# Redivision of Vector and GpSimd work before the first FFN: weight low halves and depthwise-convolution taps

A Trainium2 kernel in raw Bass, reviewed for correctness before it was run.

## The reference

~~~python
import jax, jax.numpy as jnp
from jax import lax
import numpy as np
D_MODEL = 2048
BATCH = 1
SEQ = 256
DEPTH = 2
CHUNK = 64
HEAD_DIM = 64
N_Q_HEADS = 16
N_KV_HEADS = 2
GQA_GROUP = N_Q_HEADS // N_KV_HEADS
ATTN_WIDTH = N_Q_HEADS * HEAD_DIM
KV_WIDTH = N_KV_HEADS * HEAD_DIM
WINDOW = 128
WINDOW_CHUNKS = WINDOW // CHUNK
CONV_CH = D_MODEL - ATTN_WIDTH
CONV_WIDTH = 31
SHORT_CONV_WIDTH = 3
SHORT_CONV_CH = D_MODEL
EVEN_IN = 2 * CONV_CH + ATTN_WIDTH + 2 * KV_WIDTH
ODD_IN = 3 * SHORT_CONV_CH
D_FF = -(-8 * D_MODEL // (3 * 256)) * 256
N_EVEN = (DEPTH + 1) // 2
N_ODD = DEPTH // 2
RMS_EPS = 1e-6
LN_EPS = 1e-5
MASK_VALUE = -1e30
kernel_name = 'hybrid_conformer_swa_shortconv_encoder'
def rms_norm(x, g):
    x32 = x.astype(jnp.float32)
    y = x32 * lax.rsqrt(jnp.mean(x32 * x32, axis=-1, keepdims=True) + RMS_EPS)
    return (y * g.astype(jnp.float32)).astype(x.dtype)
def layer_norm(x, g, b):
    x32 = x.astype(jnp.float32)
    mu = jnp.mean(x32, axis=-1, keepdims=True)
    xc = x32 - mu
    var = jnp.mean(xc * xc, axis=-1, keepdims=True)
    y = xc * lax.rsqrt(var + LN_EPS) * g.astype(jnp.float32) + b.astype(jnp.float32)
    return y.astype(x.dtype)
def causal_depthwise_conv(x, w):
    k, c = w.shape
    return lax.conv_general_dilated(
        x, w[:, None, :].astype(x.dtype), window_strides=(1,), padding=[(k - 1, 0)],
        dimension_numbers=('NWC', 'WIO', 'NWC'), feature_group_count=c)
def alibi_slopes():
    return jnp.exp2(-8.0 * jnp.arange(1, N_Q_HEADS + 1, dtype=jnp.float32) / N_Q_HEADS)
def banded_sink_attention(q, k, v, sinks):
    b, t = q.shape[0], q.shape[1]
    nc = t // CHUNK
    pad = WINDOW - CHUNK
    qc = q.reshape(b, nc, CHUNK, N_KV_HEADS, GQA_GROUP, HEAD_DIM)
    kp = jnp.pad(k, ((0, 0), (pad, 0), (0, 0), (0, 0))).reshape(b, nc + WINDOW_CHUNKS - 1, CHUNK, N_KV_HEADS, HEAD_DIM)
    vp = jnp.pad(v, ((0, 0), (pad, 0), (0, 0), (0, 0))).reshape(b, nc + WINDOW_CHUNKS - 1, CHUNK, N_KV_HEADS, HEAD_DIM)
    kb = jnp.concatenate([kp[:, i:i + nc] for i in range(WINDOW_CHUNKS)], axis=2)
    vb = jnp.concatenate([vp[:, i:i + nc] for i in range(WINDOW_CHUNKS)], axis=2)
    scale = HEAD_DIM ** -0.5
    scores = jnp.einsum('bcqkgd,bcskd->bckgqs', qc, kb).astype(jnp.float32) * scale
    dist = jnp.abs(pad + jnp.arange(CHUNK)[:, None] - jnp.arange(WINDOW)[None, :]).astype(jnp.float32)
    alibi = (-alibi_slopes()[:, None, None] * dist[None]).reshape(N_KV_HEADS, GQA_GROUP, CHUNK, WINDOW)
    key_pos = jnp.arange(nc)[:, None] * CHUNK - pad + jnp.arange(WINDOW)[None, :]
    valid = (key_pos >= 0)[None, :, None, None, None, :]
    scores = jnp.where(valid, scores + alibi, MASK_VALUE)
    sink = sinks.astype(jnp.float32).reshape(N_KV_HEADS, GQA_GROUP)[None, None, :, :, None, None]
    sink_col = jnp.broadcast_to(sink, scores.shape[:-1] + (1,))
    probs = jax.nn.softmax(jnp.concatenate([scores, sink_col], axis=-1), axis=-1)[..., :-1]
    out = jnp.einsum('bckgqs,bcskd->bcqkgd', probs.astype(v.dtype), vb)
    return out.reshape(b, t, ATTN_WIDTH)
def conv_attention_mixer(h, w_in, w_out, dw_w, dw_b, ln_g, ln_b, qn_g, kn_g, sinks):
    b, t, _ = h.shape
    z = h @ w_in
    s1 = CONV_CH
    s2 = 2 * CONV_CH
    s3 = s2 + ATTN_WIDTH
    s4 = s3 + KV_WIDTH
    a, gate, q, k, v = jnp.split(z, [s1, s2, s3, s4], axis=-1)
    u = a * jax.nn.sigmoid(gate)
    u = causal_depthwise_conv(u, dw_w) + dw_b
    u = jax.nn.silu(layer_norm(u, ln_g, ln_b))
    q = rms_norm(q.reshape(b, t, N_Q_HEADS, HEAD_DIM), qn_g)
    k = rms_norm(k.reshape(b, t, N_KV_HEADS, HEAD_DIM), kn_g)
    v = v.reshape(b, t, N_KV_HEADS, HEAD_DIM)
    o = banded_sink_attention(q, k, v, sinks)
    return jnp.concatenate([u, o], axis=-1) @ w_out
def short_conv_mixer(h, w_in, conv_w, w_out):
    bg, cg, u = jnp.split(h @ w_in, 3, axis=-1)
    y = bg * causal_depthwise_conv(cg * u, conv_w)
    return y @ w_out
def swiglu_ffn(h, w_gate, w_up, w_down):
    return (jax.nn.silu(h @ w_gate) * (h @ w_up)) @ w_down
def setup_inputs(seed: int = 0) -> dict:
    key = jax.random.key(seed)
    ks = jax.random.split(key, 20)
    f32 = jnp.float32
    res_scale = (2.0 * DEPTH) ** -0.5
    def nrm(k, shape, s):
        return jax.random.normal(k, shape, f32) * s
    return {
        'x': jax.random.normal(ks[0], (BATCH, SEQ, D_MODEL), f32),
        'mix_norm_g': 1.0 + nrm(ks[1], (DEPTH, D_MODEL), 0.02),
        'ffn_norm_g': 1.0 + nrm(ks[2], (DEPTH, D_MODEL), 0.02),
        'hy_w_in': nrm(ks[3], (N_EVEN, D_MODEL, EVEN_IN), D_MODEL ** -0.5),
        'hy_w_out': nrm(ks[4], (N_EVEN, D_MODEL, D_MODEL), D_MODEL ** -0.5 * res_scale),
        'conv_dw_w': nrm(ks[5], (N_EVEN, CONV_WIDTH, CONV_CH), CONV_WIDTH ** -0.5),
        'conv_dw_b': nrm(ks[6], (N_EVEN, CONV_CH), 0.02),
        'conv_ln_g': 1.0 + nrm(ks[7], (N_EVEN, CONV_CH), 0.02),
        'conv_ln_b': nrm(ks[8], (N_EVEN, CONV_CH), 0.02),
        'q_norm_g': 1.0 + nrm(ks[9], (N_EVEN, HEAD_DIM), 0.02),
        'k_norm_g': 1.0 + nrm(ks[10], (N_EVEN, HEAD_DIM), 0.02),
        'attn_sinks': nrm(ks[11], (N_EVEN, N_Q_HEADS), 1.0),
        'sc_w_in': nrm(ks[12], (N_ODD, D_MODEL, ODD_IN), D_MODEL ** -0.5),
        'sc_conv_w': nrm(ks[13], (N_ODD, SHORT_CONV_WIDTH, SHORT_CONV_CH), SHORT_CONV_WIDTH ** -0.5),
        'sc_w_out': nrm(ks[14], (N_ODD, SHORT_CONV_CH, D_MODEL), SHORT_CONV_CH ** -0.5 * res_scale),
        'ffn_w_gate': nrm(ks[15], (DEPTH, D_MODEL, D_FF), D_MODEL ** -0.5),
        'ffn_w_up': nrm(ks[16], (DEPTH, D_MODEL, D_FF), D_MODEL ** -0.5),
        'ffn_w_down': nrm(ks[17], (DEPTH, D_FF, D_MODEL), D_FF ** -0.5 * res_scale),
    }
def reference(x, mix_norm_g, ffn_norm_g, hy_w_in, hy_w_out, conv_dw_w, conv_dw_b, conv_ln_g,
              conv_ln_b, q_norm_g, k_norm_g, attn_sinks, sc_w_in, sc_conv_w, sc_w_out,
              ffn_w_gate, ffn_w_up, ffn_w_down):
    for layer in range(DEPTH):
        h = rms_norm(x, mix_norm_g[layer])
        i = layer // 2
        if layer % 2 == 0:
            x = x + conv_attention_mixer(h, hy_w_in[i], hy_w_out[i], conv_dw_w[i], conv_dw_b[i],
                                         conv_ln_g[i], conv_ln_b[i], q_norm_g[i], k_norm_g[i],
                                         attn_sinks[i])
        else:
            x = x + short_conv_mixer(h, sc_w_in[i], sc_conv_w[i], sc_w_out[i])
        h = rms_norm(x, ffn_norm_g[layer])
        x = x + swiglu_ffn(h, ffn_w_gate[layer], ffn_w_up[layer], ffn_w_down[layer])
    return x
_drawn_inputs = setup_inputs
def setup_inputs(seed=0):
    import zlib
    import numpy as np
    out = dict(_drawn_inputs(seed))
    spreads = {}
    factors = {'mix_norm_g': 3.378,
     'ffn_norm_g': 4.727,
     'conv_dw_b': 4.867,
     'conv_ln_g': 8.0,
     'conv_ln_b': 8.0,
     'q_norm_g': 8.0,
     'k_norm_g': 8.0,
     'attn_sinks': 3.106}
    for name, (base, spread) in spreads.items():
        noise = np.random.default_rng([zlib.crc32(name.encode()), seed]).standard_normal(out[name].shape)
        drawn = base * np.exp(spread * noise) if base else spread * noise
        out[name] = __import__('jax').numpy.asarray(drawn.astype(out[name].dtype))
    for name, factor in factors.items():
        out[name] = (out[name] * factor).astype(out[name].dtype)
    return out
~~~

## The kernel before

This version passed the check below.

Parts that the change does not touch are left out, as marked.

~~~python
from contextlib import ExitStack
import concourse.bass as bass
from concourse import mybir
F32 = mybir.dt.float32
F32R = mybir.dt.float32r
ALU = mybir.AluOpType
ACT = mybir.ActivationFunctionType
AX_X = mybir.AxisListType.X
P = 128
NB = 512
RING = 4
SLOT_K = 2
HB = NB // 2
HALF_K = 2 * SLOT_K
PRODUCTS = 8
SK = 3
UNIT_OPS = 17
PRODUCT_PLACES = {0: 0, 1: 1, 3: 0, 5: 3, 6: 0, 9: 2, 12: 3}
MADE = {3: 1, 6: 2, 9: 3, 12: 4}
REST_K = ((3, 7), (8, 9), (10, 11), (12, 13), (14, 15))
CHUNKS = ((0, 3), (3, 7), (7, 11))
RMS_EPS = 1e-6
LN_EPS = 1e-5
def ds(start, size):
    return bass.ds(start, size)
class Plan:
    def __init__(self):
        self.slots = 0
        self.pair_uses = [0, 0, 0]
        self.jobs = {}
        self.groups = {}
        self.bank_uses = [0, 0]
        self.highs = {}
        self.lows = {}
        self.load_of = {}
        self.on_pool = {}
        self.low_count = {}
        self.lows_by = {True: 0, False: 0}
        self.units = {}
    def operand(self, loaded, on_pool):
        if loaded:
            self.load_of[self.slots] = len(self.load_of)
        self.on_pool[self.slots] = on_pool
        self.lows_by[on_pool] += 1
        self.low_count[self.slots] = self.lows_by[on_pool]
        self.slots += 1
    def unit(self, name):
        self.units[name] = (len(self.units), self.slots, list(self.pair_uses))
        for i in range(UNIT_OPS):
            self.operand(i not in PRODUCT_PLACES, False)
        self.pair_uses = [uses + 1 for uses in self.pair_uses]
    def job(self, name, pair, k_tiles, adds=False, slot_k=SLOT_K, on_vector=False):
        if adds:
            self.pair_uses[pair] -= 1
        self.jobs[name] = (self.slots, pair, self.pair_uses[pair])
        for _ in range(k_tiles // slot_k):
            self.operand(True, self.slots % 2 == 1 and not on_vector)
        self.pair_uses[pair] += 1
    def group(self, name, high=False, low=False):
        n = len(self.groups)
        self.groups[name] = (n, n % 2, self.bank_uses[n % 2])
        self.bank_uses[n % 2] += 1
        if high:
            self.split(name, low)
    def split(self, name, low=True):
        self.highs[name] = len(self.highs)
        if low:
            self.lows[name] = len(self.lows)
def encoder_kernel(nc, x_in, w_in, w_out, sc_in, sc_out, w_gate, w_up, w_down, cols_in, tables_in, out):
    SEQ, D = x_in.shape
    FF = w_gate.shape[2]
    DEPTH = w_gate.shape[0]
    TT = SEQ // P
    KD = D // P
    KF = FF // P
    NJ = D // NB
    NF = FF // NB
    BK = NB // P
    HD, HQ, HKV = 64, 16, 2
    GQ = HQ // HKV
    AW = HQ * HD
    CC = D - AW
    KC = CC // P
    TAPS = 31
    PAD = TAPS - 1
    KVW = HKV * HD
    assert TT == 2 and DEPTH == 2 and KVW == P and 2 * KVW == HB and CC == 2 * NB and AW == 2 * NB
    SD = KD // SLOT_K
    SN = KD // HALF_K
    SH = SD // 2
    KY = max(u1 - u0 for u0, u1 in CHUNKS) * BK
    assert CHUNKS[-1][1] == NF and KD == 16 and SK == 3
    MIXG, FFNG = 0, DEPTH * KD
    DWW = FFNG + DEPTH * KD
    DWB = DWW + KC * TAPS
    LNG = DWB + KC
    LNB = LNG + KC
    SCW = LNB + KC
    QG = SCW + 3 * KD
    KG = QG + HD
    SINK = KG + HD
    NCOLS = SINK + HQ
    plan = Plan()
    for b in range(NJ):
        for t in range(TT):
            plan.group(("x", 0, b, t), high=True, low=True)
    plan.job("g0", 1, KD)
    plan.job("a0", 0, KD)
    plan.job("kv", 1, KD, slot_k=HALF_K)
    plan.group(("u", 0, 0)), plan.group(("u", 0, 1))
    plan.job("q0", 0, KD)
    plan.group("kT")
    plan.job("q1", 1, KD)
    for h in range(2):
        plan.job(("g1", h), 0, KD, slot_k=HALF_K)
        plan.job(("a1", h), 1, KD, slot_k=HALF_K)
    OUT_ORDER = ((0, 0), (0, 1), (1, 0), (1, 1), (0, 2), (1, 2), (0, 3), (1, 3))
    for g, nb in OUT_ORDER:
        plan.job(("attn_out", g, nb), nb % 2, KC // 2, adds=(g == 1))
    P_GROUPS = (2, 4, 2, 4)
    P_BEFORE = (0, 2, 6, 8)
# ... lines 122 to 124 left out
    def plan_scores(hh):
        for r in range(4):
            plan.group(("sc", hh, r))
    def plan_probs(hh):
        for r in range(P_GROUPS[hh]):
            plan.group(("p", hh, r))
    def plan_heads(g):
        for t in range(TT):
            plan.group(("o", g, t), high=True)
    plan_queries(0), plan_scores(0), plan_scores(1), plan_probs(0), plan_probs(1)
    plan_queries(1), plan_scores(2), plan_heads(0)
    plan.group(("u1", 0))
    plan_scores(3), plan_probs(2), plan_probs(3)
    plan.group(("u1", 1))
    plan_heads(1)
    plan.group("mean")
    plan.group("var")
    for q in range(KC // 2):
        plan.split(("ln", q))
    OUT_PAIRS = (0, 1, 2, 0)
    for nb in range(NJ):
        plan.job(("conv_out", nb), OUT_PAIRS[nb], KD // 2, on_vector=(nb == 0))
    def plan_sums(norm):
        for t in range(TT):
            plan.group(("x", norm, 0, t), high=True, low=True)
        plan.split(("s3", norm))
        for t in range(TT):
            plan.group(("x", norm, 1, t), high=True, low=True)
        for name in ("s1", "s2", "s4"):
            plan.split((name, norm))
        for b in range(2, NJ):
            for t in range(TT):
                plan.group(("x", norm, b, t), high=True, low=True)
    plan_sums(1)
    def down_pairs(ch):
        return (2, 1, 2, 1 if ch == len(CHUNKS) - 1 else 0)
    def chunk_slots(ch):
        return 2 * (CHUNKS[ch][1] - CHUNKS[ch][0])
    def plan_ffn(layer):
        for ch, (u0, u1) in enumerate(CHUNKS):
            for i in range(u0, u1):
                plan.unit((layer, i))
                for t in range(TT):
                    plan.group(("y", layer, i, t), high=True)
            kf, pp = (u1 - u0 - 1) * BK, down_pairs(ch)
            plan.job(("down", layer, ch, 0), pp[0], kf)
            plan.job(("down", layer, ch, 1), pp[1], kf)
            plan.job(("end", layer, ch, 0), pp[0], BK, adds=True)
            plan.job(("end", layer, ch, 1), pp[1], BK, adds=True)
            plan.job(("down", layer, ch, 2), pp[2], kf + BK)
            plan.job(("down", layer, ch, 3), pp[3], kf + BK)
    plan_ffn(0)
    for b in range(NJ):
        for t in range(TT):
            plan.group(("x", 2, b, t), high=True, low=True)
    for j in range(NJ):
        plan.job(("cg", j), 0, KD)
        plan.job(("cu", j), 1, KD)
        plan.job(("bg", j), 2, KD)
        for t in range(TT):
            plan.group(("c", j, t))
        for t in range(TT):
            plan.group(("z", j, t), high=True, low=True)
    for nb in range(NJ):
        plan.job(("sc_out", nb), OUT_PAIRS[nb], KD)
    plan_sums(3)
    plan_ffn(1)
    JOB, GROUP, HIGH, LOW, SLOTS = plan.jobs, plan.groups, plan.highs, plan.lows, plan.slots
    UNIT_BASE = [o0 for _, o0, _ in plan.units.values()]
    UNIT_OF = {o0 + i: o0 for _, o0, _ in plan.units.values() for i in range(UNIT_OPS)}
    UNIT, LOAD, ON_POOL, LOW_COUNT = plan.units, plan.load_of, plan.on_pool, plan.low_count
    with ExitStack() as ctx:
        def sb(name, shape, dt=F32, stack=ctx):
            return stack.enter_context(nc.sbuf_tensor(name, shape, dt))
        def sem(name):
            return ctx.enter_context(nc.semaphore(name))
        xs = sb("xs", [P, TT, D])
        xT_hi = sb("xT_hi", [P, KD, SEQ], F32R)
        xT_lo = sb("xT_lo", [P, KD, SEQ], F32R)
        w_raw = sb("w_raw", [P, RING, SLOT_K, NB])
        w_hi = sb("w_hi", [P, RING, SK, NB], F32R)
        w_lo = sb("w_lo", [P, RING, SK, NB], F32R)
# ... lines 207 to 250 left out
            xS_hi = sb("xS_hi", [P, SK, SK, P], F32R, late)
            xS_lo = sb("xS_lo", [P, SK, SK, P], F32R, late)
            yT_hi = sb("yT_hi", [P, KY, SEQ], F32R, late)
            yT_lo = sb("yT_lo", [P, KY, SEQ], F32R, late)
            snap = sb("snap", [P, 4, NB], F32, late)
        with ExitStack() as late:
            late.enter_context(nc.sbuf_tensor("s_raw_too", [P, 4, SK, NB], F32))
            late.enter_context(nc.sbuf_tensor("xS_too", [P, 2, SK, SK, P], F32))
            zT_hi = sb("zT_hi", [P, KD, SEQ], F32R, late)
            zT_lo = sb("zT_lo", [P, KD, SEQ], F32R, late)
            bg_tok = sb("bg_tok", [P, TT, NB], F32, late)
            cT = sb("cT", [P, BK, 2 + SEQ], F32, late)
            zc = sb("zc", [P, BK, SEQ], F32, late)
        raw0 = gated[:, :, :].rearrange("p t (k n) -> p t k n", n=P)
        sums = mixed[:, :, :].rearrange("p t (k n) -> p t k n", n=P)
        ln_sq = q_tok[:, :, :].rearrange("p t (c k) -> p (t c) k", k=SEQ)
        probs = scaled[:, :, :, :].rearrange("p t k n -> p t (k n)")
        q_sq = mixed[:, :, :]
        ln_r, ln_t = junk[:, 0:SEQ], junk[:, SEQ:2 * SEQ]
        LATE_JOBS = [(name, h) for h in range(2) for name in ("g1", "a1")]
        SHARE = 24
        pool_taps = [(c, k) for k in range(TAPS) for c in (0, 1)] + [(4, k) for k in range(SHARE)]
        pool_taps += [(c, k) for k in range(SHARE, TAPS) for c in (4, KC - 1)]
        dve_taps = [(c, k) for k in range(TAPS) for c in (2, 3)]
        U0_TAPS = len(dve_taps)
        dve_taps += [(5, k) for k in range(TAPS)]
        U1_TAPS = len(dve_taps)
        dve_taps += [(c, k) for k in range(SHARE) for c in (6, 7)] + [(6, k) for k in range(SHARE, TAPS)]
        dve_taps += [(KC - 1, TAPS)]
        ALL_TAPS = len(dve_taps)
        acc_place = {2: 0, 3: 1, 5: 0, 6: 1, 7: 0}
        FIRST_TAP, SECOND_TAPS = JOB["kv"][0] + 5, JOB[("g1", 0)][0] + 13
        def products_by(s):
            first = max(0, min(2 * (s - FIRST_TAP + 1), 2 * TAPS))
            return first + max(0, min(2 * (s - SECOND_TAPS + 1), len(pool_taps) - 2 * TAPS))
        def starts_sum(c, k):
            return k == (SHARE if c == KC - 1 else 0)
        def pool_adds(n):
            return sum(not starts_sum(*step) for step in pool_taps[:n + 1])
        banks = [ctx.enter_context(nc.psum_tensor(f"pair{p}", [P, TT, NB], F32)) for p in range(3)]
        pairs = [[banks[p][:, t, :] for t in range(TT)] for p in range(3)]
        tbank = [ctx.enter_context(nc.psum_tensor(f"tbank{b}", [P, NB], F32)) for b in range(2)]
        conv_acc = pairs[2][0]
        heads_acc = pairs[2][1]
        x_loaded = [sem(f"x_loaded{b}") for b in range(NJ)]
        cols_loaded = sem("cols_loaded")
        tables_loaded = sem("tables_loaded")
        w_loaded = [sem(f"w_loaded{r}") for r in range(RING)]
        w_hi_ready = sem("w_hi_ready")
        w_lo_dve = sem("w_lo_dve")
        w_lo_pool = sem("w_lo_pool")
        s_loaded = [sem(f"s_loaded{p}") for p in range(4)]
        t_made = sem("t_made")
        snapped = sem("snapped")
        w_sum_ready = sem("w_sum_ready")
        u2_ready = sem("u2_ready")
# ... lines 307 to 349 left out
        def low_done(engine, o):
            engine.wait_ge(w_lo_pool if ON_POOL[o] else w_lo_dve, LOW_COUNT[o])
        def raw(o):
            if o in LOAD:
# ... lines 354 to 356 left out
        def tiles_of(o):
            return slice(0, SLOT_K if o in LOAD else SK)
        def bank4(b):
            return tbank[b][:, :].rearrange("p (k n) -> p k n", n=P)
        block = ctx.enter_context(nc.Block())
        @block.sync
        def _(sp):
# ... lines 364 to 377 left out
            def load_job(s0, w, k0, slots, start):
                view = w.rearrange("(k p) n -> p k n", p=P)[:, :, ds(start, NB)]
                for q in range(slots):
                    k = k0 + SLOT_K * q
                    place_free(s0 + q)
                    load_slot(s0 + q, view[:, k:k + SLOT_K, :])
            first = w_in.rearrange("(k p) n -> p k n", p=P)
            for b in range(NJ):
                sp.dma_start(xs[:, :, blk(b)],
                             x_in.rearrange("(t p) n -> p t n", p=P)[:, :, blk(b)]).then_inc(x_loaded[b], 16)
                load_slot(b, first[:, SLOT_K * b:SLOT_K * (b + 1), ds(CC, NB)])
            load_job(JOB["g0"][0] + NJ, w_in, SLOT_K * NJ, SD - NJ, CC)
            load_job(JOB["a0"][0], w_in, 0, SD, 0)
            load_narrow(JOB["kv"][0], w_in, 2 * CC + AW)
# ... lines 392 to 398 left out
            for nb in range(NJ):
                load_job(JOB[("conv_out", nb)][0], w_out, 0, SH, nb * NB)
            def ffn(layer):
                gates = w_gate[layer].rearrange("(k p) n -> p k n", p=P)
# ... lines 403 to 410 left out
                for ch, (u0, u1) in enumerate(CHUNKS):
# ... lines 412 to 437 left out
                    load_job(JOB[("down", layer, ch, 1)][0], w, k0, n - 2, NB)
                    load_job(JOB[("end", layer, ch, 0)][0], w, k0 + SLOT_K * (n - 2), 2, 0)
                    load_job(JOB[("end", layer, ch, 1)][0], w, k0 + SLOT_K * (n - 2), 2, NB)
                    load_job(JOB[("down", layer, ch, 2)][0], w, k0, n, 2 * NB)
                    load_job(JOB[("down", layer, ch, 3)][0], w, k0, n, 3 * NB)
# ... lines 443 to 451 left out
            for nb in range(NJ):
                _, pair, uses = JOB[("down", 1, len(CHUNKS) - 1, nb)]
                sp.wait_ge(pair_read[pair], uses + 1)
                sp.dma_start(out.rearrange("(t p) n -> p t n", p=P)[:, :, blk(nb)],
                             xs[:, :, blk(nb)]).then_inc(stored, 16)
            sp.wait_ge(stored, 16 * NJ)
        @block.gpsimd
        def _(pool):
            nc.gpsimd.memset(ones[:, :], 1.0 / CC).then_inc(ones_ready, 1)
            def low(o):
                at = (slice(None), o % RING, tiles_of(o))
                pool.wait_ge(w_hi_ready, o + 1)
                nc.gpsimd.tensor_tensor(w_lo[at], raw(o), w_hi[at].bitcast(F32), ALU.subtract).then_inc(w_lo_pool, 1)
            def add_taps(a, b):
                for n in range(a, min(b, len(pool_taps))):
                    c, k = pool_taps[n]
                    if starts_sum(c, k):
                        continue
                    pool.wait_ge(product_ready, n + 1)
                    if not starts_sum(c, k - 1):
                        pool.wait_ge(pool_tap_done, pool_adds(pool_taps.index((c, k - 1))))
                    nc.gpsimd.tensor_tensor(cv[:, c, :], products[:, n % PRODUCTS, :], cv[:, c, :],
                                            ALU.add).then_inc(pool_tap_done, 1)
            first_ffn = UNIT[(0, 0)][1]
            for s in range(1, first_ffn, 2):
                if ON_POOL[s]:
                    low(s)
                add_taps(products_by(s - 2), products_by(s))
            for o in range(first_ffn, SLOTS):
                if ON_POOL[o]:
                    low(o)
        @block.tensor
        def _(pe):
            def slots(job, q0, q1, hi, lo, k0=0, last=None, adds=False):
                s0, pair, uses = JOB[job]
                last = q1 if last is None else last
                if q0 == 0 and not adds and uses:
                    pe.wait_ge(pair_read[pair], uses)
                for q in range(q0, q1):
                    s = s0 + q
                    r = s % RING
                    low_done(pe, s)
                    for kk in range(SLOT_K):
                        k = k0 + SLOT_K * q + kk
                        first, end = (q == 0 and kk == 0 and not adds), (q == last - 1 and kk == SLOT_K - 1)
                        for t in range(TT):
                            o = pairs[pair][t][:, :]
                            nc.tensor.matmul(o, hi(k, t), w_hi[:, r, kk, :], start=first, stop=False)
                            nc.tensor.matmul(o, hi(k, t), w_lo[:, r, kk, :], start=False, stop=False)
                            mm = nc.tensor.matmul(o, lo(k, t), w_hi[:, r, kk, :], start=False, stop=end)
                    mm.then_inc(w_used, 1)
            def narrow(job, q0, q1):
# ... lines 504 to 506 left out
                for q in range(q0, q1):
# ... lines 508 to 510 left out
                    for kk in range(HALF_K):
                        k = HALF_K * q + kk
                        at, c = kk // 2, slice(kk % 2 * HB, (kk % 2 + 1) * HB)
                        for t in range(TT):
# ... lines 515 to 517 left out
                            mm = nc.tensor.matmul(o, xT_lo[:, k, tok(t)], w_hi[:, r, at, c], start=False,
                                                  stop=(k == KD - 1))
                    mm.then_inc(w_used, 1)
            def x_hi(k, t):
# ... lines 522 to 538 left out
            def z_lo(k, t):
                return zT_lo[:, k, tok(t)]
            def product(o, bank, hi, lo, start, stop=True):
                r = o % RING
                low_done(pe, o)
                for k in range(SK):
                    nc.tensor.matmul(bank, hi[:, k, :], w_hi[:, r, k, :], start=(start and k == 0), stop=False)
                    nc.tensor.matmul(bank, hi[:, k, :], w_lo[:, r, k, :], start=False, stop=False)
                    mm = nc.tensor.matmul(bank, lo[:, k, :], w_hi[:, r, k, :], start=False,
                                          stop=(stop and k == SK - 1))
                mm.then_inc(w_used, 1)
            def rest(o, q, pair, first, last=(False, False)):
                r = o % RING
                low_done(pe, o)
                for kk in range(SLOT_K):
                    k = REST_K[q][kk]
                    for t in range(TT):
                        b = pairs[pair][t][:, :]
                        end = last[t] and kk == SLOT_K - 1
                        nc.tensor.matmul(b, x_hi(k, t), w_hi[:, r, kk, :], start=(first[t] and kk == 0), stop=False)
                        nc.tensor.matmul(b, x_hi(k, t), w_lo[:, r, kk, :], start=False, stop=False)
                        mm = nc.tensor.matmul(b, x_lo(k, t), w_hi[:, r, kk, :], start=False, stop=end)
# ... lines 561 to 595 left out
            def score_products(hh, r0, r1):
# ... lines 597 to 599 left out
                for r in range(r0, r1):
                    b = bank_free(("sc", hh, r))
                    e = r % 2
                    for m in range(2):
                        mm = nc.tensor.matmul(tbank[b][:, m * SEQ:m * SEQ + keys_of(t)],
                                              qT[e * HD:(e + 1) * HD, 4 * g + 2 * (r // 2) + m, tok(t)],
                                              kT[e * HD:(e + 1) * HD, g, 0:keys_of(t)], start=True, stop=True)
                    mm.then_inc(t_ready, 1)
            def prob_transposes(hh, r0, r1):
# ... lines 609 to 615 left out
            def value_products(hh, r0, r1):
                kb = 1 + hh % 2
                per = 4 // kb
                g = hh // 2
                if r0 == 0 and hh:
                    pe.wait_ge(o_ready, hh)
                for r in range(r0, r1):
# ... lines 623 to 698 left out
            def attn_out(n, q0, q1):
                g, nb = OUT_ORDER[n]
                slots(("attn_out", g, nb), q0, q1, m_hi, m_lo, k0=KC + KC // 2 * g, last=2 if g else SD,
                      adds=(g == 1))
            def heads_split(g):
                for t in range(TT):
# ... lines 705 to 717 left out
            def channel_means():
                pe.wait_ge(ones_ready, 1)
                b = bank_free("mean")
                for c in range(KC):
                    last = (c, TAPS if c == KC - 1 else TAPS - 1)
                    if last in dve_taps:
                        pe.wait_ge(tap_done, dve_taps.index(last) + 1)
                    else:
                        pe.wait_ge(pool_tap_done, pool_adds(pool_taps.index((c, TAPS - 1))))
                    mm = nc.tensor.matmul(tbank[b][:, 0:SEQ], ones[:, :], cv[:, c, :], start=(c == 0), stop=(c == KC - 1))
                mm.then_inc(t_ready, 1)
# ... lines 729 to 741 left out
            for nb in range(NJ):
                job = ("conv_out", nb)
                if nb == 0:
                    for q in range(SH):
                        pe.wait_ge(lo_ready, LOW[("ln", q)] + 1)
                        slots(job, q, q + 1, m_hi, m_lo, last=SH)
                else:
                    slots(job, 0, 2, m_hi, m_lo, last=SH)
                    read_out(("conv_out", nb - 1))
                    x_transposes(1, nb - 1)
                    slots(job, 2, SH, m_hi, m_lo)
# ... lines 753 to 755 left out
            def unit(layer, i, before=None, norm=None, last_out=None):
# ... lines 757 to 759 left out
                c = pairs[1][0][:, :]
                if norm is not None:
                    pe.wait_ge(lo_ready, LOW[("x", norm, 0, 0)] + 1)
                pe.wait_ge(pair_read[2], uses[2])
                product(o, a, xT_hi[:, 0:SK, tok(0)], xT_lo[:, 0:SK, tok(0)], True)
                if norm is not None:
                    pe.wait_ge(lo_ready, LOW[("s4", norm)] + 1)
                pe.wait_ge(pair_read[1], uses[1])
                product(o + 1, c, xS_hi[:, 2, :, :], xS_lo[:, 2, :, :], True, False)
                rest(o + 2, 0, 1, (False, True))
                if norm is not None:
                    read_out(last_out)
                    x_transposes(norm, NJ - 1)
                product(o + 3, e, xT_hi[:, 0:SK, tok(1)], xT_lo[:, 0:SK, tok(1)], True)
                if norm is not None:
                    x_split(norm, 2)
# ... lines 776 to 870 left out
        def _(act):
# ... lines 872 to 1127 left out
            def unit(layer, i, at, before=None, norm=None):
                n, o, _ = UNIT[(layer, i)]
                highs(at, o + 4)
                if before is not None:
                    silus(layer, before)
                snapshot(n, o)
                highs(o + 4, o + 7)
                if norm is not None:
                    x_highs(norm, NJ - 1)
                    x_squares(NJ - 1)
                highs(o + 7, o + 8)
                if before is not None:
                    y_highs(layer, before)
                highs(o + 8, o + 9)
                if norm is not None:
                    norm_root(norm)
                highs(o + 9, o + 10)
                highs(o + 10, o + 13)
                highs(o + 13, o + 17)
                if norm is not None:
                    act.wait_ge(rstd_ready, norm + 1)
                return o + 17
# ... lines 1150 to 1216 left out
            for nb in range(NJ):
# ... lines 1218 to 1220 left out
                if nb == 0:
                    for t in range(TT):
                        high_of_scaled(("z", NJ - 1, t), zT_hi, slice(KD - BK, KD), t)
                else:
                    if nb == 1:
# ... lines 1226 to 1233 left out
        def _(dve):
# ... lines 1235 to 1239 left out
            def lows(s_from, s_to):
                for o in range(s_from, min(s_to, SLOTS)):
                    if ON_POOL[o]:
                        continue
                    at = (slice(None), o % RING, tiles_of(o))
# ... lines 1245 to 1247 left out
            def gain(norm, b):
                base = (MIXG if norm % 2 == 0 else FFNG) + (norm // 2) * KD
                return col(base + BK * b, BK).unsqueeze(2).to_broadcast([P, BK, P])
            def x_split(norm, b):
# ... lines 1252 to 1343 left out
            def add_pair(job, nb, slots):
                s0, pair, _ = JOB[job]
                dve.wait_ge(w_used, s0 + slots)
                for t in range(TT):
                    ins = nc.vector.tensor_tensor(xs[:, t, blk(nb)], pairs[pair][t][:, :], xs[:, t, blk(nb)], ALU.add)
                ins.then_inc(pair_read[pair], 1)
            before = {step: n for n, step in enumerate(dve_taps)}
            def conv_taps(a, b):
                b = min(b, len(dve_taps))
                for n in range(a, b):
                    c, k = dve_taps[n]
                    place = acc_place[c]
                    acc = conv_acc[:, place * SEQ:(place + 1) * SEQ]
                    if k == TAPS:
                        dve.wait_ge(tap_done, before[(c, SHARE - 1)] + 1)
                        dve.wait_ge(pool_tap_done, pool_adds(len(pool_taps) - 1))
                        nc.vector.tensor_tensor(cv[:, c, :], acc, cv[:, c, :], ALU.add).then_inc(tap_done, 1)
                        continue
                    w = col(DWW + c * TAPS + k)
                    u = uT[:, c, k:k + SEQ]
                    if k == 0:
                        if n >= 2:
                            dve.wait_ge(tap_done, n)
                        nc.vector.tensor_scalar(acc, u, w, col(DWB + c), ALU.mult, ALU.add).then_inc(tap_done, 1)
                    else:
                        dve.wait_ge(tap_done, before[(c, k - 1)] + 1)
                        dest = cv[:, c, :] if k == TAPS - 1 else acc
                        nc.vector.scalar_tensor_tensor(dest, u, w, acc, ALU.mult, ALU.add).then_inc(tap_done, 1)
                return b
            link(nc.vector.memset(uT[:, :, 0:PAD], 0.0))
            nc.vector.memset(junk[:, 0:2], 0.0).then_inc(pad_ready, 1)
            dve.wait_ge(cols_loaded, 16)
            lows(0, 1)
            for b in range(NJ):
                x_split(0, b)
                lows(max(2 * b, 1), 2 * b + 1)
            norm_stats(0)
            def read_by_other(job):
                _, pair, uses = JOB[job]
                dve.wait_ge(pair_read[pair], uses + 1)
            def heads_of(x):
                return x.rearrange("p (h d) -> p h d", d=HD)
            def inverse_roots(n):
# ... lines 1387 to 1426 left out
            def score_rows(hh):
# ... lines 1428 to 1444 left out
                link(nc.vector.reduce_max(top[:, t, :], scores[t][:, :, 0:keys], AX_X))
                link(nc.vector.tensor_tensor(top[:, t, :], top[:, t, :], sink, ALU.max))
                link(nc.vector.tensor_scalar(neg_top[:, t, :], top[:, t, :], -1.0, None, ALU.mult))
                nc.vector.tensor_tensor(sink_d[:, t, :], sink, neg_top[:, t, :], ALU.add).then_inc(top_ready, 1)
# ... lines 1449 to 1455 left out
                                        rden[:, t, :].unsqueeze(2).to_broadcast([P, GQ, HD]),
                                        ALU.mult).then_inc(o_ready, 1)
            def heads_lows(g):
                for t in range(TT):
                    low_of_group(("o", g, t), oT_hi, oT_lo, slice(4 * g, 4 * g + 4), t)
            def lows_and_taps(s_from, s_to, taps, each, end):
                for s in range(s_from + s_from % 2, s_to, 2):
                    lows(s, s + 1)
                    taps = conv_taps(taps, min(taps + each, end))
                return taps
            kv0, q00, q10, z0 = (JOB[n][0] for n in ("kv", "q0", "q1", ("g1", 0)))
            ao0 = JOB[("attn_out", 0, 0)][0]
            def u_copied(*names):
                for name in names:
                    _, b, uses = GROUP[name]
                    dve.wait_ge(t_read[b], uses + 1)
            lows(8, kv0 + 4)
            read_by_other("g0")
            multiply_pair("a0")
            lows(kv0 + 4, kv0 + 6)
            u_copied(("u", 0, 0), ("u", 0, 1))
            taps = lows_and_taps(kv0 + 6, q00 + 4, 0, 4, U0_TAPS)
            key_sums()
            taps = lows_and_taps(q00 + 4, q00 + 6, taps, 6, U0_TAPS)
            key_norms()
            taps = lows_and_taps(q00 + 6, q10 + 4, taps, 7, U0_TAPS)
            query_sums(0)
            taps = lows_and_taps(q10 + 4, q10 + 6, taps, 2, U0_TAPS)
            query_norms(0)
            taps = lows_and_taps(q10 + 6, q10 + 10, taps, 6, U0_TAPS)
            score_rows(0)
            taps = lows_and_taps(q10 + 10, q10 + 12, taps, 3, U0_TAPS)
            score_rows(1)
            query_sums(1)
            taps = lows_and_taps(z0 + 4, z0 + 8, taps, 4, U0_TAPS)
            heads_out(0)
            query_norms(1)
            taps = lows_and_taps(z0 + 8, z0 + 11, taps, 4, U0_TAPS)
            heads_out(1)
            read_by_other(("g1", 0))
            multiply_narrow(0)
            taps = lows_and_taps(z0 + 11, z0 + 12, taps, 4, U0_TAPS)
            score_rows(2)
            taps = lows_and_taps(z0 + 12, z0 + 13, taps, 4, U0_TAPS)
            heads_lows(0)
            score_rows(3)
            conv_taps(taps, U0_TAPS)
            u_copied(("u1", 0))
            taps = lows_and_taps(z0 + 13, z0 + 17, U0_TAPS, 8, U1_TAPS)
            heads_out(2)
            taps = lows_and_taps(z0 + 17, ao0 + 3, taps, 8, U1_TAPS)
            multiply_narrow(1)
            taps = lows_and_taps(ao0 + 3, ao0 + 5, taps, 7, U1_TAPS)
            heads_out(3)
            conv_taps(taps, U1_TAPS)
            u_copied(("u1", 1))
            taps = lows_and_taps(ao0 + 5, ao0 + 7, U1_TAPS, 0, ALL_TAPS)
            heads_lows(1)
            taps = conv_taps(taps, taps + 10)
            taps = lows_and_taps(ao0 + 7, ao0 + 10, taps, 10, ALL_TAPS)
            add_pair(("attn_out", 1, 0), 0, 2)
            taps = lows_and_taps(ao0 + 10, ao0 + 12, taps, 10, ALL_TAPS)
            add_pair(("attn_out", 1, 1), 1, 2)
            taps = lows_and_taps(ao0 + 12, ao0 + 16, taps, 11, ALL_TAPS)
            add_pair(("attn_out", 1, 2), 2, 2)
            lows(ao0 + 16, ao0 + 17)
            conv_taps(taps, ALL_TAPS)
            n, b, _ = GROUP["mean"]
            dve.wait_ge(tap_done, len(dve_taps))
            dve.wait_ge(pool_tap_done, pool_adds(len(pool_taps) - 1))
            dve.wait_ge(t_ready, n + 1)
            for q in range(KC // 2):
# ... lines 1528 to 1545 left out
            for q in range(KC // 2):
# ... lines 1547 to 1553 left out
                nc.vector.tensor_tensor(uT_lo[:, 2 * q:2 * q + 2, :], cv[:, 2 * q:2 * q + 2, :],
                                        uT_hi[:, 2 * q:2 * q + 2, :].bitcast(F32), ALU.subtract).then_inc(lo_ready, 1)
            s0 = JOB[("conv_out", 0)][0]
            at = s0 + 4
            for nb in range(NJ - 1):
                done = s0 + SH * (nb + 1)
                lows(at, done + 3)
                add_pair(("conv_out", nb), nb, SH)
                lows(done + 3, done + 5)
                at = done + 5
# ... lines 1564 to 1594 left out
            def unit(layer, i, at, before=None, after=None, norm=None):
# ... lines 1596 to 1599 left out
                lows(o + 2, o + 3)
                if before is not None:
                    gate_sums(layer, before)
                if after is not None:
                    after()
                lows(o + 3, o + 4)
                if before is not None:
                    multiply(layer, before)
                else:
                    lows(o + 4, o + 5)
                dve.wait_ge(t_made, 4 * n + 1)
                remake(n, 2, 0, 1, 0)
                if before is not None:
                    lows(o + 4, o + 5)
                lows(o + 5, o + 7)
                if norm is not None:
                    x_split(norm, NJ - 1)
                dve.wait_ge(t_made, 4 * n + 2)
                remake(n, 3, 2, 1, 2)
                lows(o + 7, o + 8)
                if before is not None:
                    y_lows(layer, before)
                lows(o + 8, o + 9)
                if norm is not None:
                    norm_stats(norm)
                lows(o + 9, o + 10)
# ... lines 1626 to 1695 left out
            def last_conv_out():
                add_pair(("conv_out", NJ - 1), NJ - 1, SH)
            at = ffn(0, 1, at, last_conv_out, 2)
            s0 = JOB[("cg", 0)][0]
# ... lines 1700 to 1764 left out
            ffn(1, 3, at, last_sc_out, None)
            add_down(1, len(CHUNKS) - 1, NJ - 1, SLOTS)
def _columns(np, v):
    def feature_major(a):
# ... lines 1769 to 1771 left out
    def plain(a):
        a = feature_major(a)
        return a.transpose(2, 0, 1).reshape(128, -1)
    def taps(a):
        a = feature_major(a)
        return a.transpose(2, 1, 0).reshape(128, -1)
    def shared(a):
        return np.broadcast_to(np.asarray(a).reshape(1, -1), (128, np.asarray(a).size))
    return np.ascontiguousarray(np.concatenate([
# ... lines 1781 to 1791 left out
def kernel(**inputs):
# ... lines 1793 to 1804 left out
    args = [nc.dram_tensor(name, a.shape, mb.dt.from_np(a.dtype), kind="ExternalInput").ap()
            for name, a in arrays.items()]
    shape = v["x"].shape
    out = nc.dram_tensor("out_y", shape[1:], mb.dt.float32, kind="ExternalOutput").ap()
# ... lines 1809 to 1812 left out
~~~

## The change

Before the first FFN, GpSimd made the low half of the odd weight slots, those of `conv_out` 0 apart, and added convolution taps of channel groups 0, 1, 4 and 7, interleaved slot by slot. The change gives all those low halves to the Vector engine. In return it moves channel group 2 of the convolution to GpSimd, which now only adds products until the FFN starts. From the first FFN on, the odd/even sharing of low halves stays as it was, switched on by `plan.shared`.

~~~diff
--- before.py
+++ after.py
@@ -36,8 +36,9 @@
         self.on_pool = {}
         self.low_count = {}
         self.lows_by = {True: 0, False: 0}
         self.units = {}
+        self.shared = False
     def operand(self, loaded, on_pool):
         if loaded:
             self.load_of[self.slots] = len(self.load_of)
         self.on_pool[self.slots] = on_pool
@@ -48,14 +49,14 @@
         self.units[name] = (len(self.units), self.slots, list(self.pair_uses))
         for i in range(UNIT_OPS):
             self.operand(i not in PRODUCT_PLACES, False)
         self.pair_uses = [uses + 1 for uses in self.pair_uses]
-    def job(self, name, pair, k_tiles, adds=False, slot_k=SLOT_K, on_vector=False):
+    def job(self, name, pair, k_tiles, adds=False, slot_k=SLOT_K):
         if adds:
             self.pair_uses[pair] -= 1
         self.jobs[name] = (self.slots, pair, self.pair_uses[pair])
         for _ in range(k_tiles // slot_k):
-            self.operand(True, self.slots % 2 == 1 and not on_vector)
+            self.operand(True, self.slots % 2 == 1 and self.shared)
         self.pair_uses[pair] += 1
     def group(self, name, high=False, low=False):
         n = len(self.groups)
         self.groups[name] = (n, n % 2, self.bank_uses[n % 2])
@@ -142,9 +143,9 @@
     for q in range(KC // 2):
         plan.split(("ln", q))
     OUT_PAIRS = (0, 1, 2, 0)
     for nb in range(NJ):
-        plan.job(("conv_out", nb), OUT_PAIRS[nb], KD // 2, on_vector=(nb == 0))
+        plan.job(("conv_out", nb), OUT_PAIRS[nb], KD // 2)
     def plan_sums(norm):
         for t in range(TT):
             plan.group(("x", norm, 0, t), high=True, low=True)
         plan.split(("s3", norm))
@@ -155,8 +156,9 @@
         for b in range(2, NJ):
             for t in range(TT):
                 plan.group(("x", norm, b, t), high=True, low=True)
     plan_sums(1)
+    plan.shared = True
     def down_pairs(ch):
         return (2, 1, 2, 1 if ch == len(CHUNKS) - 1 else 0)
     def chunk_slots(ch):
         return 2 * (CHUNKS[ch][1] - CHUNKS[ch][0])
@@ -268,22 +270,22 @@
         q_sq = mixed[:, :, :]
         ln_r, ln_t = junk[:, 0:SEQ], junk[:, SEQ:2 * SEQ]
         LATE_JOBS = [(name, h) for h in range(2) for name in ("g1", "a1")]
         SHARE = 24
-        pool_taps = [(c, k) for k in range(TAPS) for c in (0, 1)] + [(4, k) for k in range(SHARE)]
+        pool_taps = [(c, k) for k in range(TAPS) for c in (0, 1, 2)] + [(4, k) for k in range(SHARE)]
         pool_taps += [(c, k) for k in range(SHARE, TAPS) for c in (4, KC - 1)]
-        dve_taps = [(c, k) for k in range(TAPS) for c in (2, 3)]
+        dve_taps = [(3, k) for k in range(TAPS)]
         U0_TAPS = len(dve_taps)
         dve_taps += [(5, k) for k in range(TAPS)]
         U1_TAPS = len(dve_taps)
         dve_taps += [(c, k) for k in range(SHARE) for c in (6, 7)] + [(6, k) for k in range(SHARE, TAPS)]
         dve_taps += [(KC - 1, TAPS)]
         ALL_TAPS = len(dve_taps)
-        acc_place = {2: 0, 3: 1, 5: 0, 6: 1, 7: 0}
+        acc_place = {3: 1, 5: 0, 6: 1, 7: 0}
         FIRST_TAP, SECOND_TAPS = JOB["kv"][0] + 5, JOB[("g1", 0)][0] + 13
         def products_by(s):
-            first = max(0, min(2 * (s - FIRST_TAP + 1), 2 * TAPS))
-            return first + max(0, min(2 * (s - SECOND_TAPS + 1), len(pool_taps) - 2 * TAPS))
+            first = max(0, min(3 * (s - FIRST_TAP + 1), 3 * TAPS))
+            return first + max(0, min(2 * (s - SECOND_TAPS + 1), len(pool_taps) - 3 * TAPS))
         def starts_sum(c, k):
             return k == (SHARE if c == KC - 1 else 0)
         def pool_adds(n):
             return sum(not starts_sum(*step) for step in pool_taps[:n + 1])
@@ -472,12 +474,9 @@
                         pool.wait_ge(pool_tap_done, pool_adds(pool_taps.index((c, k - 1))))
                     nc.gpsimd.tensor_tensor(cv[:, c, :], products[:, n % PRODUCTS, :], cv[:, c, :],
                                             ALU.add).then_inc(pool_tap_done, 1)
             first_ffn = UNIT[(0, 0)][1]
-            for s in range(1, first_ffn, 2):
-                if ON_POOL[s]:
-                    low(s)
-                add_taps(products_by(s - 2), products_by(s))
+            add_taps(0, len(pool_taps))
             for o in range(first_ffn, SLOTS):
                 if ON_POOL[o]:
                     low(o)
         @block.tensor
@@ -1361,9 +1360,9 @@
                         continue
                     w = col(DWW + c * TAPS + k)
                     u = uT[:, c, k:k + SEQ]
                     if k == 0:
-                        if n >= 2:
+                        if n >= 1:
                             dve.wait_ge(tap_done, n)
                         nc.vector.tensor_scalar(acc, u, w, col(DWB + c), ALU.mult, ALU.add).then_inc(tap_done, 1)
                     else:
                         dve.wait_ge(tap_done, before[(c, k - 1)] + 1)
@@ -1473,19 +1472,19 @@
             read_by_other("g0")
             multiply_pair("a0")
             lows(kv0 + 4, kv0 + 6)
             u_copied(("u", 0, 0), ("u", 0, 1))
-            taps = lows_and_taps(kv0 + 6, q00 + 4, 0, 4, U0_TAPS)
+            taps = lows_and_taps(kv0 + 6, q00 + 4, 0, 1, U0_TAPS)
             key_sums()
-            taps = lows_and_taps(q00 + 4, q00 + 6, taps, 6, U0_TAPS)
+            taps = lows_and_taps(q00 + 4, q00 + 6, taps, 2, U0_TAPS)
             key_norms()
-            taps = lows_and_taps(q00 + 6, q10 + 4, taps, 7, U0_TAPS)
+            taps = lows_and_taps(q00 + 6, q10 + 4, taps, 2, U0_TAPS)
             query_sums(0)
-            taps = lows_and_taps(q10 + 4, q10 + 6, taps, 2, U0_TAPS)
+            taps = lows_and_taps(q10 + 4, q10 + 6, taps, 1, U0_TAPS)
             query_norms(0)
-            taps = lows_and_taps(q10 + 6, q10 + 10, taps, 6, U0_TAPS)
+            taps = lows_and_taps(q10 + 6, q10 + 10, taps, 1, U0_TAPS)
             score_rows(0)
-            taps = lows_and_taps(q10 + 10, q10 + 12, taps, 3, U0_TAPS)
+            taps = lows_and_taps(q10 + 10, q10 + 12, taps, 1, U0_TAPS)
             score_rows(1)
             query_sums(1)
             taps = lows_and_taps(z0 + 4, z0 + 8, taps, 4, U0_TAPS)
             heads_out(0)
~~~

## The check

The check is the build for the chip, then a run in the instruction-level simulator with its race detector on. The run must end, and the outputs must be finite and agree with the reference within bounds. The ways it can end:

A. it passes
B. a data race: two accesses to the same memory (SBUF, PSUM or DRAM) that nothing orders, a PSUM bank conflict among them
C. a semaphore race: a wait that different increments can meet, or an increment or clear that is not ordered with a wait and can change what the wait sees
D. deadlock or hang: instructions wait on each other for ever, whether the build finds the cycle, the simulator stops, or the run times out
E. NaN or inf turns up in an output or on the way
F. wrong values: finite, but they differ from the reference by more than the check allows
G. a read of memory that was never written or still holds another tile's data, or an access out of bounds
H. the build refuses the kernel: no space, an operand or instruction that the hardware rules do not allow, or a check of the builder such as low-precision accumulation
I. the chip stops the program with an error

## The review, before the run

**Least trusted: who makes the low half of odd slots before the FFN.** `operand(True, self.slots % 2 == 1 and self.shared)` makes `ON_POOL` false for every slot below `first_ffn`. The GpSimd loop that called `low(s)` for odd `s` is gone. The Vector engine must therefore visit every slot, in order, because `LOW_COUNT[o]` is now `o + 1` on `w_lo_dve`.

Some of its call sites were written for even slots only, and the diff leaves them alone, these two among them:
- The start loop runs `lows(0, 1)`, then `lows(max(2 * b, 1), 2 * b + 1)`. This gives (1,1), (2,3), (4,5), (6,7), so slots 0, 2, 4 and 6.
- `lows_and_taps` uses `range(s_from + s_from % 2, s_to, 2)` with `lows(s, s + 1)`, which is even slots again.

`lows` itself is stateless and does not catch up. Slots 1, 3, 5 and 7 have no writer, and neither do the odd slots inside the later `lows_and_taps` ranges.

**Counts at the start.** g0 is slots 0–7 and RING is 4.
- Low(0), low(2), low(4), low(6) bring `w_lo_dve` to 1, 2, 3, 4.
- PE waits for 1, 2, 3, 4, 5 at slots 0 to 4 through `low_done(pe, s)`.
- The Vector engine's next low is slot 8, from `lows(8, kv0 + 4)`. It subtracts `w_hi` of slot 8, which lies in place 0. ACT may write that only after PE has used slot 4.
- PE cannot use slot 4 until `w_lo_dve` is 5, and only low(8) would bring the fifth increment. The cycle is closed.

The cycle can close earlier. If PE issues the transposes of x block b+1 only after the products of block b, then slot 1 waits for count 2 while the Vector engine sits in `x_split(0, 1)`. With transposes one block ahead, slot 3 waits for count 4 while `x_split(0, 3)` waits for transposes queued behind slot 3. Every order stops within g0.

**Before the stop.** If the transposes run ahead, the increment from low(2) satisfies PE's wait for slot 1. PE then multiplies by `w_lo[:, 1]`, which nobody has written, so the simulator holds NaN there. This would come first if the simulator refuses that operand or its result. The PE start-up order is not shown. `pair_read` and output DMAs are far downstream, so no output can be compared.

**Convolution counts.**
- `pool_taps` is 93 + 24 + 14 = 131 and `dve_taps` is 31 + 31 + 48 + 7 + 1 = 118. Each group's taps are covered once, group 7 being split at SHARE as before.
- `acc_place` drops 2. Group 3 keeps place 1, group 5 has place 0. The `n >= 1` guard fits a single first chain.
- `channel_means` looks up (2, 30) in `pool_taps` by membership, so group 2 is waited for correctly.
- `products_by` adds 3 per slot from FIRST_TAP = 21, ending at slot 51. The second part starts at 49, but index 93, the first group-4 product, falls at slot 50, no earlier than intended.
- The product ring of 8 keeps its distance. The previous tap of a channel is 3 back for groups 0, 1 and 2, guarded by `pool_adds`. `add_taps(0, len(pool_taps))` walks all products in order.

**Other lows.** The conv_out ranges (`lows(at, done + 3)`, `lows(done + 3, done + 5)`) are contiguous and would cover odd slots. The FFN still uses `ON_POOL` on both engines, so its GpSimd counts start cleanly from the first shared slot.

**Semaphore race, space, operand rules.** `w_lo_dve` has a single incrementing engine in program order. No new tensor, shape or dtype appears. Numerics are the same sums in the same tap order per channel.

Chances: A 1%, B 3%, C 1%, D 69%, E 9%, F 2%, G 14%, H 1%, I 0%.

Forecast: D

## The result

The version read memory that it had not written, or went out of bounds.

~~~text
RuntimeError: Attempt to read data for sbuf tensor w_lo (id: 11) accessed memory that's uninitialized
~~~

## The repair

A later version passed the same check. Against the failing version:

~~~diff
--- before.py
+++ after.py
@@ -1369,19 +1369,19 @@
                         dest = cv[:, c, :] if k == TAPS - 1 else acc
                         nc.vector.scalar_tensor_tensor(dest, u, w, acc, ALU.mult, ALU.add).then_inc(tap_done, 1)
                 return b
             link(nc.vector.memset(uT[:, :, 0:PAD], 0.0))
             nc.vector.memset(junk[:, 0:2], 0.0).then_inc(pad_ready, 1)
             dve.wait_ge(cols_loaded, 16)
             lows(0, 1)
             for b in range(NJ):
                 x_split(0, b)
-                lows(max(2 * b, 1), 2 * b + 1)
+                lows(max(2 * b, 1), 2 * b + 2)
             norm_stats(0)
             def read_by_other(job):
                 _, pair, uses = JOB[job]
                 dve.wait_ge(pair_read[pair], uses + 1)
             def heads_of(x):
                 return x.rearrange("p (h d) -> p h d", d=HD)
             def inverse_roots(n):
                 ms, r, tmp = (x[n][:, :, :] for x in (qk_ms, qk_r, qk_t))
                 dve.wait_ge(qk_root_ready, n + 1)
@@ -1453,31 +1453,31 @@
                 dve.wait_ge(pv_done, P_BEFORE[hh] + P_GROUPS[hh])
                 nc.vector.tensor_tensor(heads_of(q_tok[:, t, g * NB:(g + 1) * NB]), heads_of(heads_acc[:, :]),
                                         rden[:, t, :].unsqueeze(2).to_broadcast([P, GQ, HD]),
                                         ALU.mult).then_inc(o_ready, 1)
             def heads_lows(g):
                 for t in range(TT):
                     low_of_group(("o", g, t), oT_hi, oT_lo, slice(4 * g, 4 * g + 4), t)
             def lows_and_taps(s_from, s_to, taps, each, end):
                 for s in range(s_from + s_from % 2, s_to, 2):
-                    lows(s, s + 1)
+                    lows(s - 1, s + 1)
                     taps = conv_taps(taps, min(taps + each, end))
                 return taps
             kv0, q00, q10, z0 = (JOB[n][0] for n in ("kv", "q0", "q1", ("g1", 0)))
             ao0 = JOB[("attn_out", 0, 0)][0]
             def u_copied(*names):
                 for name in names:
                     _, b, uses = GROUP[name]
                     dve.wait_ge(t_read[b], uses + 1)
             lows(8, kv0 + 4)
             read_by_other("g0")
             multiply_pair("a0")
-            lows(kv0 + 4, kv0 + 6)
+            lows(kv0 + 4, kv0 + 5)
             u_copied(("u", 0, 0), ("u", 0, 1))
             taps = lows_and_taps(kv0 + 6, q00 + 4, 0, 1, U0_TAPS)
             key_sums()
             taps = lows_and_taps(q00 + 4, q00 + 6, taps, 2, U0_TAPS)
             key_norms()
             taps = lows_and_taps(q00 + 6, q10 + 4, taps, 2, U0_TAPS)
             query_sums(0)
             taps = lows_and_taps(q10 + 4, q10 + 6, taps, 1, U0_TAPS)
             query_norms(0)
@@ -1511,19 +1511,19 @@
             taps = lows_and_taps(ao0 + 5, ao0 + 7, U1_TAPS, 0, ALL_TAPS)
             heads_lows(1)
             taps = conv_taps(taps, taps + 10)
             taps = lows_and_taps(ao0 + 7, ao0 + 10, taps, 10, ALL_TAPS)
             add_pair(("attn_out", 1, 0), 0, 2)
             taps = lows_and_taps(ao0 + 10, ao0 + 12, taps, 10, ALL_TAPS)
             add_pair(("attn_out", 1, 1), 1, 2)
             taps = lows_and_taps(ao0 + 12, ao0 + 16, taps, 11, ALL_TAPS)
             add_pair(("attn_out", 1, 2), 2, 2)
-            lows(ao0 + 16, ao0 + 17)
+            lows(ao0 + 15, ao0 + 17)
             conv_taps(taps, ALL_TAPS)
             n, b, _ = GROUP["mean"]
             dve.wait_ge(tap_done, len(dve_taps))
             dve.wait_ge(pool_tap_done, pool_adds(len(pool_taps) - 1))
             dve.wait_ge(t_ready, n + 1)
             for q in range(KC // 2):
                 part = cv[:, 2 * q:2 * q + 2, :]
                 nc.vector.tensor_tensor(part, part, tbank[b][:, 0:SEQ].unsqueeze(1).to_broadcast([P, 2, SEQ]),
                                         ALU.subtract).then_inc(cv_centered, 1)
~~~

## Which parts matter

Each of these was run through the same check:

- only the part of the repair at lines 1378 to 1378 (from `lows(max(2 * b, 1), 2 * b + 1)`) of the failing version: deadlocked ("DeadlockException: Deadlock detected! / simulate(): machine quiescent with 52 timeline(s) still parked — deadlock: /   core 0 I-113: parked on SemWait { wait: SyncWait { sync_type: semaphore, id: 111, ant_name: Some("w_lo_dve"), wait_mode: sem_ge_imm, wait_value: Some(27), wait_reg: None }, receive_overhead_ns: 0 }")
- the repair without its part at lines 1462 to 1462 (from `lows(s, s + 1)`) of the failing version: deadlocked ("DeadlockException: Deadlock detected! / simulate(): machine quiescent with 52 timeline(s) still parked — deadlock: /   core 0 I-109: parked on SemWait { wait: SyncWait { sync_type: semaphore, id: 111, ant_name: Some("w_lo_dve"), wait_mode: sem_ge_imm, wait_value: Some(25), wait_reg: None }, receive_overhead_ns: 0 }")
- the repair without its part at lines 1474 to 1474 (from `lows(kv0 + 4, kv0 + 6)`) of the failing version: failed with a data race ("RaceCondition: Single-core race (core 0) / WRITE(w_lo) without proper synchronization with prior op WRITE(w_lo) which is DVE instruction #48, but this WRITE is only synchronized with DVE instructions through #46. / Prior Instruction I-16082 : DVE TensorTensor wait:S[w_hi_ready]>=22 out=[dt.float32r@w_lo_set+1536:[[6144, 128], [1, 1024]]] in=[dt.float32@w_raw_set+1024:[[4096, 128], [1, 1024]], dt.float32@w_hi_set+1536:[[6144, 128], [1, 1024]]] op=AluOpType.subtract  update:S[w_lo_dve]++1")
- the repair without its part at lines 1520 to 1520 (from `lows(ao0 + 16, ao0 + 17)`) of the failing version: deadlocked ("DeadlockException: Deadlock detected! / simulate(): machine quiescent with 42 timeline(s) still parked — deadlock: /   core 0 I-12787: parked on DeviceAcquire { device: Engine { engine: PE, component: WAIT_STAGE }, role: OTHER, parts: DeviceParts { mask: 65535, mode: 0 } }")
- only the part of the repair at lines 1462 to 1462 (from `lows(s, s + 1)`) of the failing version: read memory that it had not written, or went out of bounds, as before
- only the part of the repair at lines 1474 to 1474 (from `lows(kv0 + 4, kv0 + 6)`) of the failing version: read memory that it had not written, or went out of bounds, as before

## Why

**Fault.** `operand(True, self.slots % 2 == 1 and self.shared)` gives every loaded slot before `plan.shared = True` to the Vector engine, and the GpSimd loop that made the odd lows is gone. `low_done` therefore waits on `w_lo_dve` for `LOW_COUNT[o]`, which is `o + 1` for these slots. The Vector call sites in the start loop and in `lows_and_taps` still visit even slots only.

In the start loop, `lows(max(2 * b, 1), 2 * b + 1)` gives (1,1), (2,3), (4,5) and (6,7). With `lows(0, 1)` before it, the lows made are those of slots 0, 2, 4 and 6.

**How the message arises.** The semaphore counts lows; it does not name slots.
- Low(0) brings `w_lo_dve` to 1, which is slot 0's wait.
- Low(2), after `x_split(0, 1)`, brings it to 2. That is slot 1's wait, so PE passes it.
- PE then reads `w_lo[:, 1, ...]`, since 1 % RING is 1. No low has written that place.

The message names only the tensor `w_lo`. Slot 1 is the earliest slot that fits. That PE got past slot 1's wait implies that the x blocks were transposed far enough ahead for low(2) to run; the start-up lines are left out.

**The repair.** All four changed parts make the Vector engine write each slot once, in order, so that, before the FFN, count `o + 1` means slot `o` is written.
- Line 1378, to `2 * b + 2`, makes slots 1, 3, 5 and 7, and it removes the printed error. Alone it ends in a deadlock on 27. Lows run through slot 21 (count 22), then 22, 24, 26, 28 and 30 give counts 23 to 27. Slot 26 needs 27, which only low(30) supplies, and slot 30 shares place 2 with slot 26.
- Line 1462, to `lows(s - 1, s + 1)`, makes the odd slots in the tap ranges. Without it, lows through slot 20 give 21, then 22, 24, 26 and 28 give 22 to 25. Slot 24 needs 25, from low(28) in the same place 0. The run parked on 25.
- Line 1474, to `kv0 + 5`, is no cure for the first failure. `lows(kv0 + 4, kv0 + 6)` already made slot 21, and with line 1462 repaired, `lows(21, 23)` would make it again. The race report shows this: `w_hi_ready` at 22 is slot 21, and offset 1536 is place 1.
- Line 1520 adds slot 67. The repaired tap ranges end at slot 66, and `lows(ao0 + 16, ao0 + 17)` makes only slot 68. Without it the run deadlocks. The printed line names a PE wait stage, and the exact chain there is not settled.

Lines 1462 and 1474 alone left the first error as it was. The repair without line 1378, and line 1520 alone, were not run. The repair is a cure: the missing values are produced. The tap redivision is untouched by it and passed with it.

**Not settled.** The deadlock messages on 27 and 25 name no engine, so the parked waiter may be PE or another user of `low_done`. Whether the failing version would have hung after the bad read was not run.

## On a chip

By the code, yes: PE would multiply by whatever bytes lay in place 1 of `w_lo`, since nothing makes it wait for a write. The counts then say it would hang in g0, at slot 4 at the latest, whose wait for a fifth increment only low(8) can meet; the Trainium skill's "Debugging Trainium Hangs" page lists unsatisfiable semaphore waits as a cause of hangs. Neither was run on a chip.

## The review in hindsight

The review named the cause: even-only call sites, odd slots with no writer, and increments of later slots meeting the waits of earlier ones. It chose D instead of G.

"Every order stops within g0" agrees with the counts; what went wrong is using it to rank the deadlock first. Its main count lets PE walk through slots 0 to 3 and stop at slot 4, and that walk passes slot 1 on low(2)'s increment. Its second case, "With transposes one block ahead, slot 3 waits for count 4", also has PE past slot 1. Both therefore include the read of `w_lo[:, 1]` before the stop. Of its three orders, only the strict one, with block 1's transposes after block 0's products, stops PE ahead of that read.

The review saw this under "Before the stop", but made it depend on whether the simulator refuses the operand or its result, and gave G 14%. Listing PE's first operand read after each satisfied wait, from `LOW_COUNT`, `o % RING` and the order of the Vector lows, would have put the unwritten read first in two of its three orders. The start-up order that chooses among them is left out, so certainty was not available.

The convolution counts it cleared held: the repair left the taps alone and passed.

## What to carry to other kernels

When work moves from one engine to another, check every call site on the receiving engine for full coverage, each item once and in order; here a gap gave an unwritten read or a deadlock, and a double visit gave a race. A cumulative semaphore does not say which item was made: a later item's increment can let a consumer through to a place nobody wrote. When a skipped item leads both to a bad read and to a stall, trace the consumer step by step and see which it meets first. After fixing one range, recheck where it joins its neighbours.
